# A change to a kernel

A Trainium2 kernel in raw Bass. Each change is traced through the code before it is run; then its result is given, and at the end why.

## The inputs

From the reference program:

~~~python
D_MODEL = 1024
BATCH = 1
SEQ = 256
DEPTH = 2
MEM_LEN = 256
N_BRANCHES = 4
MIX_WIDTH = D_MODEL // N_BRANCHES
HEAD_DIM = 64
MIX_HEADS = MIX_WIDTH // HEAD_DIM
NSA_CMP_LEN = 32
NSA_CMP_STRIDE = 16
NSA_SLC_LEN = 64
NSA_TOP_N = 8
NSA_WINDOW = 512
Q_BLOCK = 128
FORCE_BONUS = 1e4
N_BUCKETS = 32
MAX_DISTANCE = 128
RET_CHUNK = 128
ROPE_BASE = 10000.0
RET_NORM_EPS = 1e-5
RWKV_DECAY_LORA = 32
RWKV_AAA_LORA = 32
RWKV_GATE_LORA = 64
RWKV_GN_EPS = 64e-5
RWKV_SIZES = (MIX_WIDTH, MIX_WIDTH, MIX_WIDTH, RWKV_DECAY_LORA, RWKV_AAA_LORA, RWKV_GATE_LORA)
RWKV_COLS = sum(RWKV_SIZES)
CONV_WIDTH = 3
XA_HEADS = 4
XA_HEAD_DIM = D_MODEL // XA_HEADS
D_FF = 4 * D_MODEL
IN_SIZES = (MIX_WIDTH, 6 * HEAD_DIM, 3 * MIX_HEADS, 4 * MIX_WIDTH, RWKV_COLS, 3 * MIX_WIDTH, N_BRANCHES * D_MODEL)
IN_COLS = sum(IN_SIZES)
RMS_EPS = 1e-6
NEG_INF = -1e30
N_EVEN = (DEPTH + 1) // 2
N_ODD = DEPTH // 2
EPS = 1e-6
LRU_WIDTH = D_MODEL // 2
LRU_BLOCKS = 8
CONV_W = 4
LRU_C = 8.0
def setup_inputs(seed=0):
    out = dict(first_inputs(seed))
    for name, value in second_inputs(seed + 1).items():
        if name != "x":
            out[name + "_2"] = value
    return out
def setup_inputs(seed=0):
    import zlib
    import numpy as np
    out = dict(_drawn_inputs(seed))
    spreads = {}
    factors = {'nsa_cmp_pe': 5.785,
     'ret_norm_g': 5.321,
     'rwkv_w2': 3.366,
     'rwkv_a0': 2.883,
     'rwkv_k_k': 5.744,
     'rwkv_k_a': 4.569,
     'rwkv_ln_g': 5.78,
     'rwkv_ln_b': 6.197,
     'ln_xa_pre': 2.961,
     'ln_xa_post': 2.781,
     'ln_mlp_pre': 3.108,
     'ln_mlp_post': 3.304,
     'norm_mix_2': 6.098,
     'norm_ffn_2': 5.494,
     'norm_final_2': 8.184,
     'ev_conv_b_2': 6.596,
     'ev_ga_w_2': 3.684,
     'ev_ga_b_2': 27.174,
     'ev_gx_b_2': 8.0,
     'ev_f_b_2': 62.812,
     'od_gate_b_2': 8.0,
     'od_head_norm_2': 25.347}
    for name, (base, spread) in spreads.items():
        noise = np.random.default_rng([zlib.crc32(name.encode()), seed]).standard_normal(out[name].shape)
        drawn = base * np.exp(spread * noise) if base else spread * noise
        out[name] = jnp.asarray(drawn.astype(out[name].dtype))
    for name, factor in factors.items():
        out[name] = (out[name] * factor).astype(out[name].dtype)
    return out
~~~

## The kernel

This version passes the check below. Parts that the changes do not touch are left out, as marked.

~~~python
import math
from contextlib import ExitStack
import numpy as np
import concourse.bass as bass
from concourse import mybir
F32 = mybir.dt.float32
U32 = mybir.dt.uint32
I32 = mybir.dt.int32
ALU = mybir.AluOpType
ACT = mybir.ActivationFunctionType
AX = mybir.AxisListType.X
P = 128
D = 1024
T = 256
NT = T // P
KD = D // P
DEPTH = 2
HD = 64
H = 4
MW = H * HD
CH = 64
NC = T // CH
# ... lines 23 to 31 stand in the diff
NEXP = 8
BIG, SMALL = 128, 64
PAIRS = NEXP // 2
STEP = 256
UPS = FFE // STEP
LEVELS = [2, 4, 8, 16, 32, 64]
# ... lines 38 to 41 left out
    half = NBUCKET // 2
# ... lines 43 to 49 left out
PARAMS = dict([(n, DEPTH * KD) for n in GAINS] + [("peT", DEPTH * CMP_LEN), ("muT", DEPTH * 7)] + [(n, DEPTH * 2) for n in VECS]
              + [("convw", DEPTH * 6), ("convw2", 16)] + [(n, 4) for n in VEC2]
              + [("fb", 1), ("routw", KD * NEXP), ("gw2", 512), ("w2s", DEPTH * MW), ("a2s", DEPTH * MW), ("g2s", DEPTH * MW),
                 ("retg", DEPTH * MW), ("lng", DEPTH * MW), ("lnb", DEPTH * MW)])
PARAM_AT = dict(zip(PARAMS, np.cumsum([0] + list(PARAMS.values())).tolist()))
PARAM_W = sum(PARAMS.values())
GAIN_W = len(GAINS) * DEPTH * KD
def slabs_of(n):
    return [(c, min(c + 512, n)) for c in range(0, n, 512)]
IN_SLABS = ([(0, KS0), (KS0, RET0), (RET0, RET0 + 512), (RET0 + 512, RWKV0), (CONV0, CONV0 + 512), (CONV0 + 512, GATE0),
# ... lines 60 to 63 left out
def start_of(slabs, c0):
    return sum((c1 - b0) * D for b0, c1 in slabs[:[b for b, _ in slabs].index(c0)])
def tiled(w, slabs):
    return np.concatenate([w[:, c0:c1].reshape(KD, P, c1 - c0).transpose(1, 0, 2).ravel() for c0, c1 in slabs])
def stepped(w):
    return np.ascontiguousarray(w.reshape(KD, P, -1, STEP).transpose(2, 1, 0, 3)).reshape(-1, P, KD * STEP)
def in_twos(w):
# ... lines 71 to 77 stand in the diff
    return np.concatenate([lora, k, r, v], axis=1)
def by_parity(w, axis):
    shape = w.shape
    w = w.reshape(shape[:axis] + (2, 2, HD) + shape[axis + 1:])
    return np.ascontiguousarray(np.swapaxes(w, axis, axis + 1)).reshape(shape)
def laid_out(inputs):
    f = {n: np.asarray(v) for n, v in inputs.items()}
    o = {"x": f["x"], "mem": f["mem"]}
    o["w_in"] = np.stack([tiled(front(f["w_in"][l]), IN_SLABS) for l in range(DEPTH)])
    for n in ("w_mix_out", "xa_wq", "xa_wkv", "xa_wo", "ev_w_out_2", "od_w_out_2"):
        o[n] = np.stack([tiled(w, slabs_of(w.shape[1])) for w in f[n]])
# ... lines 89 to 95 stand in the diff
    o["mlp_w1"] = np.stack([in_twos(stepped(w)) for w in f["mlp_w1"]])
    o["ev_ffn_w13"] = np.concatenate([stepped(f["ev_ffn_w1_2"][0]), stepped(f["ev_ffn_w3_2"][0])], axis=2)
    o["od_exp_w13"] = np.stack([np.concatenate([stepped(f["od_exp_w1_2"][0][e]), stepped(f["od_exp_w3_2"][0][e])], axis=2) for e in range(NEXP)])
    for n in ("mlp_w2", "ev_ffn_w2_2", "od_exp_w2_2"):
        w = f[n] if n != "od_exp_w2_2" else f[n][0]
        o[n] = np.ascontiguousarray(w.reshape(w.shape[0], -1, 2, P, D).transpose(0, 1, 3, 2, 4)).reshape(w.shape[0], -1, P, 2 * D)
# ... lines 102 to 104 left out
    for n in GAINS:
        p[n] = f[n].reshape(DEPTH, KD, P).transpose(2, 0, 1)
    p["peT"] = f["nsa_cmp_pe"].transpose(2, 0, 1)
    p["muT"] = rwkv_order(f["rwkv_mu"]).reshape(DEPTH, 7, P).transpose(2, 0, 1)
    for n in VECS:
        p[n] = f[n].reshape(DEPTH, 2, P).transpose(2, 0, 1)
    p["convw"] = f["conv_w"].reshape(DEPTH, 3, 2, P).transpose(3, 0, 1, 2)
    p["convw2"] = f["ev_conv_w_2"][0].reshape(4, 4, P).transpose(2, 0, 1)
    for n in VEC2:
        p[n] = f[n][0].reshape(4, P).T
    p["fb"] = f["ev_f_b_2"].T
    p["routw"] = f["od_router_2"][0].reshape(KD, P, NEXP).transpose(1, 0, 2)
    p["gw2"] = f["od_gate_w2_2"][0]
    for n, src, row in (("w2s", "rwkv_w2", 0), ("a2s", "rwkv_a2", 32), ("g2s", "rwkv_g2", HD)):
        p[n] = np.zeros((P, DEPTH, MW), np.float32)
        p[n][row:row + f[src].shape[1]] = (by_parity(f[src], 2) if n == "g2s" else f[src]).transpose(1, 0, 2)
    for n, src in (("retg", f["ret_norm_g"]), ("lng", by_parity(f["rwkv_ln_g"], 1)), ("lnb", by_parity(f["rwkv_ln_b"], 1))):
        p[n] = np.broadcast_to(src, (P, DEPTH, MW))
    params = np.zeros((P, PARAM_W), np.float32)
    for n, v in p.items():
        params[0:v.shape[0], PARAM_AT[n]:PARAM_AT[n] + PARAMS[n]] = v.reshape(v.shape[0], -1)
# ... lines 126 to 131 left out
    o["bias"] = np.ascontiguousarray(table.reshape(NT, P, T, 2, 2).transpose(1, 0, 4, 3, 2)).reshape(P, -1)
# ... lines 133 to 138 left out
    o["lru_gate_w"] = gd.reshape(P, -1)
# ... lines 140 to 177 left out
        self.sem = ctx.enter_context(nc.semaphore(name))
# ... lines 179 to 185 left out
def build(nc, a, out):
# ... lines 187 to 193 left out
    def sem(name):
        return count_of(name).sem
    def value(s, count):
        return count if loop.reg is None else loop.reg * s.per_round + count
    def up(name, by=1):
        s = count_of(name)
        s.posted += by
        if loop.reg is not None:
            loop.touched[(s, "")] = s.per_round
        return by
    def at(name):
        return value(count_of(name), count_of(name).posted)
    def due(who, name, by=1):
        s = count_of(name)
        s.taken[who] = s.taken.get(who, 0) + by
        if loop.reg is not None:
            loop.touched[(s, who)] = s.per_round
        return value(s, s.taken[who])
# ... lines 212 to 229 left out
    with ctx:
# ... lines 231 to 241 left out
        work = sb("work", [P, 16 * UNIT])
        cst = sb("cst", [P, C_W])
        resets = sb("resets", [P, HC, CH])
        ps = ctx.enter_context(nc.psum_tensor("ps", [P, 8, 512], F32))
        stat = sb("stat", [P, 64])
        st2 = sb("st2", [P, 64])
        def U(n, units=1, off=0, size=None, parts=P):
            size = units * UNIT if size is None else size
            return work[0:parts, n * UNIT + off:n * UNIT + off + size]
        def banks(b, n=1, parts=P):
            return ps[0:parts, b:b + n, :].rearrange("p b c -> p (b c)")
        ident = cst[:, C_IDENT:C_IDENT + 128]
# ... lines 254 to 258 left out
        def param(name, pattern, parts=P, **sizes):
# ... lines 260 to 279 left out
        load, key, by_size, rank_f = (fbT[:, 6688 + 8 * i:6696 + 8 * i] for i in range(4))
# ... lines 281 to 322 left out
        def halves_of(n, half=0):
# ... lines 324 to 405 left out
        class Ring:
# ... lines 407 to 410 left out
            def load(self, sp, parts, end=None):
                n, b = self.loaded, self.loaded % len(self.bufs)
                self.loaded += 1
                self.ends.append(end or (self.used, 1))
                if n >= len(self.bufs):
                    name, by = self.ends[n - len(self.bufs)]
                    sp.wait_ge(sem(name), due("sp", name, by))
                full = f"{self.name}_full{b}"
                for dst, src in parts:
                    sp.dma_start(dst(self.bufs[b]), src).then_inc(sem(full), up(full, 16))
            def take(self, pe, parts=1):
                b = self.taken % len(self.bufs)
                self.taken += 1
                full = f"{self.name}_full{b}"
                pe.wait_ge(sem(full), due("pe", full, 16 * parts))
                return self.bufs[b]
        ringA, ringB = (Ring(n, [buf[:, i, :] for i in range(2)]) for n, buf in (("slabA", slabA), ("slabB", slabB)))
        up_rings = (Ring("up_a", [slabA[:, 0, :], slabA[:, 1, :]], "up_a"), Ring("up_b", [fbT[:, 0:4096]], "up_b"))
        down_rings = (Ring("down_a", [slabB[:, 0, :], slabB[:, 1, :]], "down_a"), Ring("down_b", [fbT[:, 4096:6144]], "down_b"))
        def block_of(w, start, width, parts=P):
            return bass.AP(tensor=w.tensor, offset=w.offset + start, ap=[[width, parts], [1, width]])
        def cols(w, slabs, c0):
            n = dict(slabs)[c0] - c0
            return (lambda s: s[:, 0:KD * n]), block_of(w, start_of(slabs, c0), KD * n)
# ... lines 435 to 443 left out
        def _(sp):
            def linear(w, n, ends, first=0):
                for c0, end in zip(range(first, n, 512), ends):
                    ringA.load(sp, [cols(w, slabs_of(n), c0)], end)
            def groups(n):
                return "proj_ready", n
            def whole(s):
                return s
            def ffn_steps(steps, gated, w13, w2, last=None):
                for n in range(steps + 1):
                    if n < steps and gated:
                        ringA.load(sp, [(whole, w13[n])], ("hidden_psum", 2) if n < plain_steps(gated) else ("up_products", 4))
                    elif n < steps and n % 2 == 0:
                        ringA.load(sp, [(whole, w13[n // 2])], ("hidden_psum", 4) if n < plain_steps(gated) else ("up_products", 4))
                    if n:
                        ringB.load(sp, [(whole, w2[n - 1])], last if n == steps else None)
            for t in range(NT):
                sp.dma_start(x[:, t, :], a["x"][0, t * P:(t + 1) * P, :]).then_inc(sem(f"x_loaded{t}"), up(f"x_loaded{t}", 16))
                if t == 0:
                    sp.dma_start(cst[:, 0:C_RMASK], a["consts"][:, 0:C_RMASK]).then_inc(sem("ident_loaded"), up("ident_loaded", 16))
# ... lines 464 to 472 stand in the diff
                    for half in range(2):
                        ringA.load(sp, [cols(w, IN_SLABS, GATE0 + m * D + half * 512)], groups(4) if (i, half) == (3, 0) else None)
                        if half == 0:
                            ringB.load(sp, [(whole, a["w_branch"][l, m])], ("side_psum", KD))
                rows = (None, ("rows_psum", 2))
                linear(a["w_mix_out"][l], D, rows)
                of_last_gates = 2
                for c0, n in ((0, of_last_gates + 2), (512, 4)):
                    ringA.load(sp, [cols(a["xa_wkv"][l], slabs_of(2 * D), c0)], groups(n))
                linear(a["xa_wq"][l], D, 2 * [groups(4)])
                linear(a["xa_wkv"][l], 2 * D, 2 * [groups(4)], first=D)
# ... lines 484 to 486 left out
            for (c0, _), n in zip(EVEN_SLABS, (1, 2, 2, 4, 4, 2)):
                ringA.load(sp, [cols(a["ev_w_in_2"], EVEN_SLABS, c0)], groups(n))
            linear(a["ev_w_out_2"][0], D, sums)
            ffn_steps(FF2 // STEP, True, a["ev_ffn_w13"], a["ev_ffn_w2_2"][0])
            for (c0, _), n in zip(ODD_SLABS, (1, 2, 2, 2, 2, 2, 2)):
                ringA.load(sp, [cols(a["od_w_in_2"], ODD_SLABS, c0)], groups(n))
            linear(a["od_w_out_2"][0], D, sums)
            sp.wait_ge(sem("experts_ranked"), due("sp", "experts_ranked"))
            of = {}
            def id_of(g, side):
                r = g // UPS + PAIRS * side
                if r not in of:
                    of[r] = sp.value_load(expert[:, r:r + 1], min_val=0, max_val=NEXP - 1)
                return of[r]
            def up_slab(g, side):
                if g < PAIRS * UPS:
                    up_rings[side].load(sp, [(whole, a["od_exp_w13"][bass.ds(id_of(g, side), 1), g % UPS, :, :].rearrange("e p n -> p (e n)"))])
            def down_slab(g, side):
                if g < PAIRS * UPS:
                    down_rings[side].load(sp, [(whole, a["od_exp_w2_2"][bass.ds(id_of(g, side), 1), g % UPS, :, :].rearrange("e p n -> p (e n)"))])
# ... lines 507 to 515 left out
            for t in (1, 0):
                sp.wait_ge(sem("result_rows"), due("sp", "result_rows"))
                sp.dma_start(out[0, t * P:(t + 1) * P, :], x[:, t, :]).then_inc(sem("result_out"), up("result_out", 16))
            sp.wait_ge(sem("result_out"), due("sp", "result_out", 32))
# ... lines 520 to 522 left out
        def _(pool):
            def row(ap1, parts):
                return bass.AP(tensor=ap1.tensor, offset=ap1.offset, ap=[[0, parts], [1, ap1.shape[0]]])
# ... lines 526 to 538 left out
            with nc.allow_non_contiguous_dma(reason="rows for every partition"):
# ... lines 540 to 556 left out
                pool.wait_ge(sem("nsa_done"), due("pool", "nsa_done", DEPTH))
# ... lines 558 to 562 left out
        def _(pe):
# ... lines 564 to 569 left out
            def group(pieces):
                g = proj["pe"]
                proj["pe"] += 1
                if proj["held"] == PROJ:
                    pe.wait_ge(sem("proj_free"), due("pe", "proj_free"))
                else:
                    proj["held"] += 1
                for lhs, rhs, rows, c0, n in pieces:
                    for k in range(KD):
                        last = mm(ps[0:rows, g % PROJ, c0:c0 + n], lhs(k), rhs(k), start=(k == 0), stop=(k == KD - 1))
                last.then_inc(sem("proj_ready"), up("proj_ready"))
# ... lines 581 to 588 left out
                    pe.wait_ge(sem("proj_free"), due("pe", "proj_free"))
# ... lines 590 to 608 left out
            def chT(slab, n, c0, width, dst=0):
                v = kview(slab, n)
                return (lambda k: v[:, k, c0:c0 + width]), (lambda k: hT[:, k, :]), width, dst, T
            def rowsof(slab, n, c0, width, t, dst=0, src=None):
                v, s = kview(slab, n), (hT if src is None else src)
                return (lambda k: s[:, k, t * P:(t + 1) * P]), (lambda k: v[:, k, c0:c0 + width]), P, dst, width
# ... lines 615 to 625 left out
            def split_groups(groups, then_T):
                first = proj["pe"]
                for g in range(first, first + len(groups)):
                    if proj["held"] == PROJ:
                        pe.wait_ge(sem("proj_free"), due("pe", "proj_free"))
                    else:
                        proj["held"] += 1
                proj["pe"] += len(groups)
                for t in range(NT):
# ... lines 635 to 637 left out
                    for g, pieces in enumerate(groups, first):
                        for p, (lhs, rhs, rows, c0, n) in enumerate(pieces):
                            for k in range(KD):
                                if g == first and p == 0 and k == KD // 2:
                                    take_hT(1)
                                last = mm(ps[0:rows, g % PROJ, c0 + t * P:c0 + (t + 1) * P], lhs(k), hT[:, k, t * P:(t + 1) * P], start=(k == 0), stop=(k == KD - 1))
# ... lines 644 to 654 left out
                last.then_inc(sem("weightsT_psum"), up("weightsT_psum"))
            def nsa(l):
                qT = U(2, size=512).rearrange("p (c t) -> p c t", c=2)
                kT = U(3, off=512, size=512).rearrange("p (b t) -> p b t", b=2)
                vr = U(4, size=256).rearrange("p (t c) -> p t c", t=NT)
                s = ringA.take(pe)
# ... lines 661 to 686 stand in the diff
                    n = NCMP if kind == 0 else (t + 1) * P
                    for h in range(H):
                        r = slice(HD * (h % 2), HD * (h % 2 + 1))
                        last = mm(ps[:, 4 + h % 2, h // 2 * n:(h // 2 + 1) * n],
                                  qT[r, h // 2, t * P:(t + 1) * P], kcT[r] if kind == 0 else kT[r, kind - 1, 0:n], start=True, stop=True)
                    last.then_inc(sem("scores"), up("scores"))
                nsa_scores(0)
                for i in range(3 * NT):
                    t, kind = i // 3, i % 3
                    next_inputs(i)
                    softmax_turn(NCMP if kind == 0 else (t + 1) * P)
# ... lines 698 to 701 left out
                    for h in range(H):
                        o = ps[HD * (h % 2):HD * (h % 2 + 1), 3, (h // 2) * T + t * P:(h // 2) * T + (t + 1) * P]
                        q = h % 2 * 2 + h // 2
                        if kind == 0:
                            last = mm(o, vc, PT[0:NCMP, q * P:(q + 1) * P], start=(t == 0 and h < 2), stop=False, skip_group_check=True)
                        else:
                            for s2 in range(t + 1):
                                last = mm(o, vr[:, s2, (kind - 1) * HD:kind * HD], PT[:, ((t + 1) * q + s2) * P:((t + 1) * q + s2 + 1) * P],
                                          start=False, stop=(kind == 2 and t == 1 and s2 == 1), skip_group_check=True)
                    last.then_inc(sem("attn_out"), up("attn_out"))
            def next_inputs(i):
                if i % 2 == 0:
                    side["slab"] = ringA.take(pe)
                s = side["slab"]
                if i < 4:
                    group([rowsof(s, 512, 0, 512, i % 2)])
                elif i < 6:
                    group([chT(s, 512, 256 * (i % 2) + P * j, P, T * j) for j in range(2)])
                else:
                    group([chT(s, 256, P * j, P, T * j) for j in range(2)])
            def rwkv_inputs(i):
                if i % 4 == 0:
                    side["slab"] = ringA.take(pe)
                n = 512 if i < 4 else CONV0 - RWKV0 - 512
                group([chT(side["slab"], n, P * (i % 4), P)])
# ... lines 727 to 898 left out
                pe.wait_ge(sem("proj_free"), due("pe", "proj_free", proj["held"]))
# ... lines 900 to 906 left out
                    pe.wait_ge(sem("proj_free"), due("pe", "proj_free"))
# ... lines 908 to 961 left out
                        pe.wait_ge(sem("proj_free"), due("pe", "proj_free"))
# ... lines 963 to 997 left out
                pe.wait_ge(sem("proj_free"), due("pe", "proj_free", proj["held"]))
# ... lines 999 to 1418 left out
            def turn_spread(parts):
                pe.wait_ge(sem("pick_gates"), due("pe", "pick_gates", len(parts) * NT))
# ... lines 1421 to 1515 left out
        def _(act):
            def A(o, i, f=ACT.Copy, **kw):
                nc.scalar.activation(o, i, f, **kw).then_inc(sem("act_order"), up("act_order"))
                act.wait_ge(sem("act_order"), at("act_order"))
            def take():
                act.wait_ge(sem("proj_ready"), due("act", "proj_ready"))
                b = proj["act"] % PROJ
                proj["act"] += 1
                return ps[:, b, :]
            def side_gates(n):
                for u in range(gated["act"], gated["act"] + n):
# ... lines 1527 to 1531 left out
                    nc.scalar.activation(half[:, T:2 * T], ps[:, side_bank(u), T:2 * T], ACT.Copy).then_inc(sem("side_gate"), up("side_gate"))
# ... lines 1533 to 1537 left out
            def paired_gates():
                while proj["act"] % PROJ != gate_pairs[0] % PROJ:
                    proj["act"] += 1
                for i, u in enumerate(gate_pairs):
                    for c in (slice(0, 4), slice(4, 7)):
                        nc.scalar.activation(gate_products(i)[:, c, :], take()[:, 0:(c.stop - c.start) * P].rearrange("p (c t) -> p c t", t=P), ACT.Copy).then_inc(sem("proj_free"), up("proj_free"))
                        act.wait_ge(sem("proj_free"), at("proj_free"))
# ... lines 1545 to 1549 left out
                    for j in range(2):
# ... lines 1551 to 1553 left out
                        nc.scalar.activation(half[:, T:2 * T], ps[:, b, j * T:(j + 1) * T], ACT.Copy).then_inc(sem(done), up(done))
                        act.wait_ge(sem(done), at(done))
                        nc.scalar.activation(half[:, 0:T], gate_joined(i)[:, 2 * j:2 * j + 2, :].rearrange("p q t -> p (q t)"), ACT.Sigmoid).then_inc(sem("side_gate"), up("side_gate"))
# ... lines 1557 to 1563 left out
            def two_heads(dst, h, p, scale=1.0, done=True):
                A(dst[:, h, :], p[0:HD, 0:T], scale=scale)
                nc.scalar.activation(dst[:, h + 1, :], p[HD:P, 0:T], ACT.Copy, scale=scale).then_inc(sem("proj_free"), up("proj_free"))
                act.wait_ge(sem("proj_free"), at("proj_free"))
            def load_root():
                A(stat[:, 60:61], stat[:, 60:61], ACT.Sqrt)
            def mean_square(rows, m):
                A(U(12), rows, ACT.Square, accum_out=m)
# ... lines 1572 to 1592 left out
            drained = list(range(DEPTH + 1))
            def ffn_products(steps, gated):
# ... lines 1595 to 1600 left out
                for i in range(plain_steps(gated), steps):
                    for w in range(1 + gated):
                        p = products_in(i, w, gated)
                        for part, c in enumerate((slice(0, 4), slice(4, 7))):
                            act.wait_ge(sem("up_products"), due("act", "up_products"))
                            nc.scalar.activation(p[:, c, :], ps[:, up_bank(i, w, part, steps), 0:(c.stop - c.start) * P].rearrange("p (c t) -> p c t", t=P), ACT.Copy).then_inc(sem("products_out"), up("products_out"))
# ... lines 1607 to 1612 left out
                    if i == steps - 2:
                        act.wait_ge(sem("slabB_used"), accumulated)
                        nc.scalar.activation(U(12, size=512), ps[:, 1, :], ACT.Copy).then_inc(sem("products_out"), up("products_out"))
# ... lines 1616 to 1621 left out
            for l in range(DEPTH):
# ... lines 1623 to 1628 left out
                vr = U(4, size=256).rearrange("p (t c) -> p t c", t=NT)
                def columns(dst):
                    nc.scalar.activation(dst, take()[:, 0:T], ACT.Copy).then_inc(sem("proj_free"), up("proj_free"))
                    act.wait_ge(sem("proj_free"), at("proj_free"))
                for i in range(2):
                    columns(qT[:, i, :])
# ... lines 1635 to 1651 stand in the diff
                qk, vg = (U(i).rearrange("p (t c) -> p t c", t=NT) for i in (6, 7))
                def next_inputs(i):
                    p, dst = take(), qk[:, i, :] if i < 2 else U(14 + (i - 4) // 2, off=512 * (i % 2), size=512)
                    if i in (2, 3):
                        A(vg[:, i - 2, 0:MW], p[:, 0:MW])
                        nc.scalar.activation(vg[:, i - 2, MW:2 * MW], p[:, MW:2 * MW], ACT.Silu).then_inc(sem("proj_free"), up("proj_free"))
                        act.wait_ge(sem("proj_free"), at("proj_free"))
                    else:
                        nc.scalar.activation(dst, p, ACT.Copy).then_inc(sem("proj_free"), up("proj_free"))
                        act.wait_ge(sem("proj_free"), at("proj_free"))
                for t in range(NT):
                    for kind, n in enumerate((NCMP, (t + 1) * P, (t + 1) * P)):
                        softmax(n)
                        next_inputs(3 * t + kind)
                nc.scalar.activation(stat[:, 60:61], stat[:, 60:61], ACT.Copy).then_inc(sem("ret_inputs"), up("ret_inputs"))
                act.wait_ge(sem("ret_inputs"), at("ret_inputs"))
                next_inputs(6)
                nc.scalar.activation(stat[:, 60:61], stat[:, 60:61], ACT.Copy).then_inc(sem("conv_inputs"), up("conv_inputs"))
                act.wait_ge(sem("conv_inputs"), at("conv_inputs"))
                act.wait_ge(sem("rwkv_z_cleared"), due("act", "rwkv_z_cleared"))
                for i in range(7):
# ... lines 1673 to 1675 left out
                    if i in (3, 6):
                        nc.scalar.activation(stat[:, 60:61], stat[:, 60:61], ACT.Copy).then_inc(sem("rwkv_inputs"), up("rwkv_inputs"))
# ... lines 1678 to 1680 left out
                A(lora[0:32], lora[0:32], ACT.Tanh)
                nc.scalar.activation(lora[HD:P], lora[HD:P], ACT.Sigmoid).then_inc(sem("rwkv_lora"), up("rwkv_lora"))
                act.wait_ge(sem("rwkv_lora"), at("rwkv_lora"))
                act.wait_ge(sem("rwkv_lora_psum"), due("act", "rwkv_lora_psum"))
                for b, name, dst in ((4, "rwkv_w0", rw_w), (5, "rwkv_a0", rw_a)):
                    for hp in range(2):
                        done = "rwkv_sigmoids" if b == 5 and hp else "act_order"
                        nc.scalar.activation(dst[:, hp, :], ps[:, b, hp * T:(hp + 1) * T], ACT.Sigmoid, bias=vecs[name][:, l, hp:hp + 1]).then_inc(sem(done), up(done))
# ... lines 1689 to 1691 left out
                A(rw_before, rw_before, ACT.Exp)
                A(rw_factor, rw_factor, ACT.Exp)
                A(rw_up, rw_cs, ACT.Exp)
# ... lines 1695 to 1705 left out
                for i in range(2):
                    nc.scalar.activation(xk[:, 2 * i:2 * i + 2, :].rearrange("p c t -> p (c t)"), take(), ACT.Copy).then_inc(sem("proj_free"), up("proj_free"))
                    act.wait_ge(sem("proj_free"), at("proj_free"))
                for u in range(cross_units):
# ... lines 1710 to 1713 left out
                    for c in (slice(0, 4), slice(4, 7)):
                        if u > 1 and c.start == 0:
                            act.wait_ge(sem("unit_taken"), due("act", "unit_taken"))
                        nc.scalar.activation(unit_products(u)[:, c, :], take()[:, 0:(c.stop - c.start) * P].rearrange("p (c t) -> p c t", t=P), ACT.Copy).then_inc(sem("proj_free"), up("proj_free"))
                        act.wait_ge(sem("proj_free"), at("proj_free"))
                    units_out.append(count_of("proj_free").posted)
                act.wait_ge(sem("unit_taken"), due("act", "unit_taken", 2))
                for t in range(NT):
                    act.wait_ge(sem("cross_out_psum"), due("act", "cross_out_psum"))
                    nc.scalar.activation(xo[:, :, t * P:(t + 1) * P], banks(2 * t, 2).rearrange("p (c t) -> p c t", c=KD), ACT.Copy).then_inc(sem("cross_out"), up("cross_out"))
# ... lines 1724 to 1730 left out
            nc.scalar.activation(U(2, off=0, size=256, parts=8), take()[0:8, 0:T], ACT.Identity, bias=fb[:, 0:1]).then_inc(sem("proj_free"), up("proj_free"))
            act.wait_ge(sem("proj_free"), at("proj_free"))
            act.wait_ge(sem("lru_pad"), due("act", "lru_pad"))
            for i in range(2):
                nc.scalar.activation(xr[:, 2 * i:2 * i + 2, 3:T + 3], take().rearrange("p (c t) -> p c t", c=2), ACT.Copy).then_inc(sem("proj_free"), up("proj_free"))
                act.wait_ge(sem("proj_free"), at("proj_free"))
            for i in range(2):
                nc.scalar.activation(yr[:, 2 * i:2 * i + 2, :].rearrange("p c t -> p (c t)"), take(), ACT.Copy).then_inc(sem("proj_free"), up("proj_free"))
                act.wait_ge(sem("proj_free"), at("proj_free"))
            nc.scalar.activation(stat[:, 60:61], stat[:, 60:61], ACT.Copy).then_inc(sem("even_inputs"), up("even_inputs"))
# ... lines 1741 to 1749 left out
            nc.scalar.activation(U(2, off=768, size=256, parts=8), U(2, off=768, size=256, parts=8), ACT.Ln, bias=1.0).then_inc(sem("lru_exp"), up("lru_exp"))
# ... lines 1751 to 1754 left out
            for w, n in enumerate(("ev_ga_b_2", "ev_gx_b_2")):
                for c in range(4):
                    done = "lru_sigmoids" if w and c == 3 else "act_order"
                    nc.scalar.activation(lru[w][:, c * T:(c + 1) * T], banks(4 + 2 * w, 2)[:, c * T:(c + 1) * T], ACT.Sigmoid, bias=vec2[n][:, c:c + 1]).then_inc(sem(done), up(done))
# ... lines 1759 to 1771 left out
            for t in range(NT):
                nc.scalar.activation(fv[:, t, :], take(), ACT.Copy).then_inc(sem("proj_free"), up("proj_free"))
                act.wait_ge(sem("proj_free"), at("proj_free"))
            nc.scalar.activation(stat[:, 60:61], stat[:, 60:61], ACT.Copy).then_inc(sem("even_inputs"), up("even_inputs"))
# ... lines 1776 to 1782 left out
            def fox_turned(g):
                act.wait_ge(sem("fox_turned"), due("act", "fox_turned"))
                n = 512 * (g // 2 + 1)
                nc.scalar.activation(fox_PT(g), banks(6, 2)[:, 512 * (g == 1):512 * (g == 1) + n], ACT.Copy).then_inc(sem("fox_PT"), up("fox_PT"))
                act.wait_ge(sem("fox_PT"), at("fox_PT"))
            def fox_columns(t):
                act.wait_ge(sem("fox_out_psum"), due("act", "fox_out_psum"))
                nc.scalar.activation(merged[:, 4:8, t * P:(t + 1) * P], ps[:, 3, :].rearrange("p (c t) -> p c t", c=4), ACT.Copy).then_inc(sem("fox_out"), up("fox_out"))
# ... lines 1791 to 1805 left out
            nc.scalar.activation(U(15, off=0, size=256, parts=16), take()[0:16, 0:T], ACT.Copy).then_inc(sem("proj_free"), up("proj_free"))
            act.wait_ge(sem("proj_free"), at("proj_free"))
            nc.scalar.activation(stat[:, 60:61], stat[:, 60:61], ACT.Copy).then_inc(sem("gla_inputs"), up("gla_inputs"))
            act.wait_ge(sem("gla_inputs"), at("gla_inputs"))
            def columns_in(dst, i, sc):
                nc.scalar.activation(dst[:, 2 * i:2 * i + 2, :].rearrange("p c t -> p (c t)"), take(), ACT.Copy, scale=sc).then_inc(sem("proj_free"), up("proj_free"))
                act.wait_ge(sem("proj_free"), at("proj_free"))
            def rows_in(dst, i, f):
                half, t = i // 2, i % 2
                nc.scalar.activation(dst[:, t, 512 * half:512 * (half + 1)], take(), f).then_inc(sem("proj_free"), up("proj_free"))
                act.wait_ge(sem("proj_free"), at("proj_free"))
# ... lines 1817 to 1838 left out
            nc.scalar.activation(stat[:, 60:61], stat[:, 60:61], ACT.Copy).then_inc(sem("gla_v"), up("gla_v"))
# ... lines 1840 to 1859 left out
            with act.If(fullest <= 8 * BIG):
# ... lines 1861 to 1866 left out
                for g in range(1, PAIRS * UPS):
                    act.wait_ge(sem("up_products"), due("act", "up_products"))
                    nc.scalar.activation(products_a[:, 0:4, :], ps[:, 0, 0:4 * P].rearrange("p (c n) -> p c n", n=P), ACT.Copy).then_inc(sem("products_out"), up("products_out"))
# ... lines 1870 to 1874 left out
                    nc.scalar.activation(products_a[:, 4:7, :], ps[:, 0, 0:3 * P].rearrange("p (c n) -> p c n", n=P), ACT.Copy).then_inc(sem("products_out"), up("products_out"))
# ... lines 1876 to 1887 left out
        def _(dve):
            v = nc.vector
            def V(ins):
                ins.then_inc(sem("dve_order"), up("dve_order"))
                dve.wait_ge(sem("dve_order"), at("dve_order"))
# ... lines 1893 to 1902 left out
            def copy(o, i):
                V(v.tensor_copy(o, i))
# ... lines 1905 to 2018 left out
            def ffn_products(steps, gated):
# ... lines 2020 to 2048 left out
                def combine(i, w, d, done="dve_order"):
                    p = products_in(i, w, gated)
                    both = U(2, off=512, size=2 * P).rearrange("p (c t) -> p c t", c=2)
                    dve.wait_ge(sem("products_out"), due("dve", "products_out", 2))
                    add(d[:, 0:4:3, :], p[:, 1:4:2, :], p[:, 0:1, :].broadcast_to([P, 2, P]))
                    add(both, p[:, 2:5:2, :], d[:, 3:4, :].broadcast_to([P, 2, P]))
                    add(d[:, 1:3, :], both, p[:, 5:7, :])
                    v.tensor_tensor(d[:, 3, :], both[:, 1, :], p[:, 2, :], ALU.add).then_inc(sem(done), up(done))
# ... lines 2057 to 2111 left out
                hidden(i, "hidden_ready")
                first_tokens()
                if gated:
                    up_sums(i + 1, 1)
                second_tokens()
                if gated:
# ... lines 2118 to 2123 stand in the diff
            dve.wait_ge(sem("gains_loaded"), due("dve", "gains_loaded", 16))
            for t in range(NT):
                dve.wait_ge(sem(f"x_loaded{t}"), due("dve", f"x_loaded{t}", 16))
                norm_rows(x, hrows, t)
                norm_columns(gT["ln_mix_pre"][:, 0, :], hT, t)
            for l in range(DEPTH):
                if l == 0:
# ... lines 2131 to 2137 stand in the diff
                        norm_rows(mem, U(10, 2).rearrange("p (n d) -> p n d", n=NT), t, 4)
                dve.wait_ge(sem("cmp_inputs"), due("dve", "cmp_inputs"))
                for c in range(2):
                    win = kT[:, c, :].rearrange("p (n l) -> p n l", l=CMP_STRIDE)
                    for half in range(2):
                        r = slice(half * CMP_STRIDE, (half + 1) * CMP_STRIDE)
                        done = "cmp_windows" if c and half else "dve_order"
                        v.tensor_tensor(X[HD * half:HD * (half + 1), c, :, :], win[:, half:half + NCMP, :], peT[:, l, r].unsqueeze(1).broadcast_to([HD, NCMP, CMP_STRIDE]), ALU.add).then_inc(sem(done), up(done))
                        dve.wait_ge(sem(done), at(done))
                if l == 0:
# ... lines 2148 to 2155 stand in the diff
                    dve.wait_ge(sem("bias_table"), due("dve", "bias_table", 16))
                    dve.wait_ge(sem("decay_loaded"), due("dve", "decay_loaded", 16))
                g3 = U(4, off=512, size=24).rearrange("p (t c a b) -> p t a c b", t=NT, c=2, a=2)
                for t in range(NT):
                    for kind, n in enumerate((NCMP, (t + 1) * P, (t + 1) * P)):
                        def gate():
# ... lines 2162 to 2165 left out
                        softmax(n, HD ** -0.5, bias[:, t, :, :, CMP_LEN - 1::CMP_STRIDE] if kind == 0 else bias[:, t, :, :, 0:n], gate, after="attn_out" if t or kind else None)
# ... lines 2167 to 2195 left out
                def head_norm(o3, src, n, eps, parts, tmp3):
                    m, q = st2[0:parts, 32:32 + n], st2[0:parts, 48:48 + n]
                    red(m, src, ALU.add)
                    ts(m, m, 1.0 / HD, None, ALU.mult)
                    sub(o3, src, m.unsqueeze(2).broadcast_to([parts, n, HD]))
# ... lines 2201 to 2203 left out
                    mul(o3, o3, q.unsqueeze(2).broadcast_to([parts, n, HD]))
# ... lines 2205 to 2218 left out
                V(v.memset(cu[:, :, 0:2], 0.0))
# ... lines 2220 to 2226 left out
                def lerp(c0, c1, done):
# ... lines 2228 to 2349 left out
                    dve.wait_ge(sem("proj_free"), units_out.pop(0))
# ... lines 2351 to 2367 left out
                    dve.wait_ge(sem("proj_free"), units_out.pop(0))
# ... lines 2369 to 2522 left out
            parts = gla_cs.rearrange("p h (n a t) -> p (h n) a t", n=NT, a=2)
# ... lines 2524 to 2648 left out
            with dve.If(fullest <= 8 * BIG):
# ... lines 2650 to 2664 left out
                def take_slots(p, first, bank, n):
                    dve.wait_ge(sem("slots_a_psum"), due("dve", "slots_a_psum", n))
                    src, ks = slots_psum(bank, n), slice(first, first + 2 * n)
                    gains = gain[:, ks, :].rearrange("p (b k) o -> p b k o", k=2)
                    then(v.tensor_tensor(slots_a(p)[:, ks, :].rearrange("p (b k) c -> p b k c", k=2), src[:, :, :, 0:BIG], gains.broadcast_to([P, n, 2, BIG]), ALU.mult))
                    v.tensor_tensor(slots_b(p)[:, ks, :].rearrange("p (b k) c -> p b k c", k=2), src[:, :, :, BIG:BIG + SMALL], gains.broadcast_to([P, n, 2, SMALL]), ALU.mult).then_inc(sem("slots_a"), up("slots_a"))
# ... lines 2671 to 2804 left out
            with dve.Else():
# ... lines 2806 to 2808 left out
                v.tensor_copy(U(4, off=64, size=T, parts=NEXP), ps[0:NEXP, 1, 0:T]).then_inc(sem("router_T"), up("router_T"))
# ... lines 2810 to 2833 left out
def kernel(**inputs):
# ... lines 2835 to 2842 left out
    for key, value in arrays.items():
        args[key[3:]] = nc.dram_tensor(key, value.shape, _mybir.dt.from_np(value.dtype), kind="ExternalInput").ap()
# ... lines 2845 to 2848 left out
~~~

## The check

Each version is built for the chip and then run in the instruction-level simulator with its race detector on. The run must end, and the outputs must be finite and agree with the reference within bounds. A version can fail by a data race, a semaphore race, a deadlock, NaN or inf, wrong values, a read of memory that it has not written, or a refusal by the build. The simulator fills memory that was never written with NaN and refuses most reads of bytes that still belong to an earlier tile. The race detector takes semaphore waits and drains, with what follows from them, as order. Queue order serves between TensorE's matmuls and transposes, except in the row-tile case below; on another engine it does not order a compute instruction's write after an earlier compute instruction's read, whatever the distance. It also counts as data races, when nothing orders them, two engines on one PSUM bank and 32-partition quadrant, reads included; two matmuls from different row tiles of one tiling mode into one bank and quadrant; and two Pool instructions in which different Q7 cores both read or both write the same 16 partitions, the cores being counted from each operand's start partition. A wait on an engine's compute instruction covers its earlier compute instructions. Most reads of SBUF or PSUM bytes last written under another tensor's name are refused, padding included.

## Change 1, to the kernel above

~~~diff
--- before.py
+++ after.py
@@ -23,9 +23,10 @@
 HC = H * NC
 UNIT = 1024
 Q0, KV0, G0, RET0, RWKV0, CONV0, GATE0 = np.cumsum([0, MW, 8 * HD, 3 * H, 4 * MW, 3 * MW + 128, 3 * MW]).tolist()
-VS0, KS0 = KV0 + 2 * HD, KV0 + 3 * HD
+KS0, VS0 = KV0 + 2 * HD, KV0 + 6 * HD
 CMP_LEN, CMP_STRIDE = 32, 16
 NCMP = (T - CMP_LEN) // CMP_STRIDE + 1
+CMP_ROWS = 32
 NBUCKET = 32
 NEG = -1e30
 FF1, FF2, FFE = 4096, 2816, 3584
@@ -71,7 +72,7 @@
     return np.ascontiguousarray(w.reshape(-1, 2, P, KD * STEP).transpose(0, 2, 1, 3)).reshape(-1, P, 2 * KD * STEP)
 def front(w):
     q, kc, vc, ks, vs, kw, vw, rest = np.split(w, [MW + HD * i for i in range(7)], axis=1)
-    w = np.concatenate([q, kc, vc, vs, ks, ks, kw, kw, vw, rest], axis=1)
+    w = np.concatenate([q, kc, vc, ks, ks, kw, kw, vs, vw, rest], axis=1)
     return np.concatenate([w[:, :RWKV0], rwkv_order(w[:, RWKV0:CONV0]), w[:, CONV0:]], axis=1)
 def rwkv_order(w):
     r, k, v, lora = np.split(w, [MW, 2 * MW, 3 * MW], axis=1)
@@ -89,7 +90,7 @@
     o["ev_w_in_2"] = tiled(f["ev_w_in_2"][0], EVEN_SLABS)
     o["od_w_in_2"] = tiled(f["od_w_in_2"][0], ODD_SLABS)
     cw = f["nsa_cmp_w"].reshape(DEPTH, 2, 2, CMP_STRIDE, HD, HD).transpose(0, 2, 4, 1, 3, 5).reshape(DEPTH, P, 2, CMP_STRIDE, HD)
-    o["nsa_cmp_w"] = np.concatenate([np.concatenate([cw[:, :, 0], cw[:, :, 0]], axis=3).reshape(DEPTH, P, -1), cw[:, :, 1].reshape(DEPTH, P, -1)], axis=2)
+    o["nsa_cmp_w"] = np.concatenate([cw[:, :, 0], cw[:, :, 1]], axis=3).reshape(DEPTH, P, -1)
     wb = f["w_branch"].copy()
     wb[:, 2] = by_parity(wb[:, 2], 1)
     o["w_branch"] = np.ascontiguousarray(wb.reshape(DEPTH, 4, 2, P, D).transpose(0, 1, 3, 2, 4)).reshape(DEPTH, 4, P, 2 * D)
@@ -464,9 +465,9 @@
             sp.dma_start(prm[:, 0:GAIN_W], a["params"][:, 0:GAIN_W]).then_inc(sem("gains_loaded"), up("gains_loaded", 16))
             for l in range(DEPTH):
                 w = a["w_in"][l]
-                for c0, n in ((0, 4), (KS0, 3)):
-                    ringA.load(sp, [cols(w, IN_SLABS, c0)], groups(n))
-                ringA.load(sp, [(lambda s: s[:, 0:3 * CMP_STRIDE * HD], a["nsa_cmp_w"][l])], ("cmp_psum", 1))
+                for c0 in (0, KS0):
+                    ringA.load(sp, [cols(w, IN_SLABS, c0)], groups(3))
+                ringA.load(sp, [(lambda s: s[:, 0:2 * CMP_STRIDE * HD], a["nsa_cmp_w"][l])], ("cmp_psum", 1))
                 for c0, n in ((RET0, 2), (RET0 + 512, 2), (CONV0, 2), (CONV0 + 512, 1), (RWKV0, 4), (RWKV0 + 512, 3)):
                     ringA.load(sp, [cols(w, IN_SLABS, c0)], groups(n))
                 for i, m in enumerate(SIDE):
@@ -661,26 +662,27 @@
                 split_groups([[chT(s, KS0, c0, P)] for c0 in (Q0, Q0 + P, KV0)], hrows)
                 if l == 0:
                     pe.wait_ge(sem("consts_loaded"), due("pe", "consts_loaded", 16))
-                group([rowsof(s, KS0, VS0, HD, t, HD * t) for t in range(NT)])
                 n = RET0 - KS0
                 s = ringA.take(pe)
                 group([chT(s, n, 0, P)])
                 group([chT(s, n, P, P)])
-                group([rowsof(s, n, 2 * P, n - 2 * P, t, P * t) for t in range(NT)])
+                group([rowsof(s, n, VS0 - KS0, RET0 - VS0, t, (RET0 - VS0) * t) for t in range(NT)])
                 if l == 0:
                     norm_T(U(10, 2).rearrange("p (n d) -> p n d", n=NT))
                 cw = ringA.take(pe)
-                ck = cw[:, 0:CMP_STRIDE * P].rearrange("p (l e) -> p l e", l=CMP_STRIDE)
-                cv = cw[:, CMP_STRIDE * P:CMP_STRIDE * (P + HD)].rearrange("p (l e) -> p l e", l=CMP_STRIDE)
-                X = U(5, size=2 * NCMP * CMP_STRIDE).rearrange("p (c n l) -> p c n l", c=2, l=CMP_STRIDE)
+                ckv = cw[:, 0:CMP_STRIDE * P].rearrange("p (l e) -> p l e", l=CMP_STRIDE)
+                both = U(5, size=2 * CMP_ROWS * CMP_STRIDE).rearrange("p (m l) -> p m l", l=CMP_STRIDE)
                 pe.wait_ge(sem("cmp_windows"), due("pe", "cmp_windows"))
                 for i in range(CMP_STRIDE):
-                    mm(ps[:, 3, 0:NCMP], ck[:, i, :], X[:, 0, :, i], start=(i == 0), stop=(i == CMP_STRIDE - 1))
-                for i in range(CMP_STRIDE):
-                    last = mm(ps[0:NCMP, 3, 64:64 + HD], X[:, 1, :, i], cv[:, i, :], start=(i == 0), stop=(i == CMP_STRIDE - 1))
+                    last = mm(ps[0:CMP_ROWS + NCMP, 3, 0:P], both[:, 0:CMP_ROWS + NCMP, i], ckv[:, i, :], start=(i == 0), stop=(i == CMP_STRIDE - 1))
                 last.then_inc(sem("cmp_psum"), up("cmp_psum"))
                 kcT = U(4, off=256, size=NCMP)
                 vc = U(4, off=320, size=HD, parts=NCMP)
+                kc_rows = U(4, off=384, size=HD, parts=NCMP)
+                pe.wait_ge(sem("cmp_rows"), due("pe", "cmp_rows"))
+                for half in range(2):
+                    last = mm(ps[HD * half:HD * (half + 1), 7, 0:NCMP], kc_rows, ident[0:NCMP, 0:NCMP], start=True, stop=True)
+                last.then_inc(sem("cmp_turned"), up("cmp_turned"))
                 pe.wait_ge(sem("cmp_ready"), due("pe", "cmp_ready"))
                 def nsa_scores(i):
                     t, kind = i // 3, i % 3
@@ -1635,17 +1637,15 @@
                 two_heads(U(3, parts=HD, size=512).rearrange("p (b t) -> p b t", b=2), 0, take())
                 nc.scalar.activation(stat[:, 60:61], stat[:, 60:61], ACT.Copy).then_inc(sem("cmp_inputs"), up("cmp_inputs"))
                 act.wait_ge(sem("cmp_inputs"), at("cmp_inputs"))
-                nc.scalar.activation(vr[:, :, 0:HD], take()[:, 0:2 * HD].rearrange("p (t c) -> p t c", t=NT), ACT.Copy).then_inc(sem("proj_free"), up("proj_free"))
-                act.wait_ge(sem("proj_free"), at("proj_free"))
                 if l == 0:
                     act.wait_ge(sem("mem_loaded"), due("act", "mem_loaded", 16))
                     for t in range(NT):
                         mean_square(mem[:, t, :], stat[:, 4 + t:5 + t])
                 for i in range(2):
                     columns(kT[:, i, :])
-                p = take()[:, 0:2 * P].rearrange("p (t c) -> p t c", t=NT)
-                A(vr[:, :, HD:P], p[:, :, 0:HD])
-                nc.scalar.activation(U(4, off=512, size=24).rearrange("p (t c) -> p t c", t=NT), p[:, :, HD:HD + 12], ACT.Sigmoid).then_inc(sem("proj_free"), up("proj_free"))
+                p = take()[:, 0:NT * (RET0 - VS0)].rearrange("p (t c) -> p t c", t=NT)
+                A(vr[:, :, :], p[:, :, 0:P])
+                nc.scalar.activation(U(4, off=512, size=24).rearrange("p (t c) -> p t c", t=NT), p[:, :, P:P + 12], ACT.Sigmoid).then_inc(sem("proj_free"), up("proj_free"))
                 act.wait_ge(sem("proj_free"), at("proj_free"))
                 nc.scalar.activation(stat[:, 60:61], stat[:, 60:61], ACT.Copy).then_inc(sem("nsa_inputs"), up("nsa_inputs"))
                 act.wait_ge(sem("nsa_inputs"), at("nsa_inputs"))
@@ -2118,6 +2118,7 @@
                     gate_of(i + 1)
                 hidden(i + 1, "hidden_ready")
             V(v.memset(stat[:, :], 0.0))
+            V(v.memset(U(5), 0.0))
             V(v.memset(resets[:, :, :], 1.0))
             v.memset(resets[:, :, 0:1], 0.0).then_inc(sem("cleared"), up("cleared"))
             dve.wait_ge(sem("cleared"), at("cleared"))
@@ -2131,7 +2132,7 @@
                     dve.wait_ge(sem("consts_loaded"), due("dve", "consts_loaded", 16))
                     dve.wait_ge(sem("params_loaded"), due("dve", "params_loaded", 16))
                 kT = U(3, parts=HD, size=512).rearrange("p (b t) -> p b t", b=2)
-                X = U(5, size=2 * NCMP * CMP_STRIDE).rearrange("p (c n l) -> p c n l", c=2, l=CMP_STRIDE)
+                X = U(5, size=2 * CMP_ROWS * CMP_STRIDE).rearrange("p (c n l) -> p c n l", c=2, l=CMP_STRIDE)[:, :, 0:NCMP, :]
                 if l == 0:
                     mem = merged[:, :, :].rearrange("p k t -> p (k t)").rearrange("p (n d) -> p n d", n=NT)
                     for t in range(NT):
@@ -2148,8 +2149,11 @@
                     for t in range(NT):
                         norm_columns(None, memT, t)
                 dve.wait_ge(sem("cmp_psum"), due("dve", "cmp_psum"))
-                copy(U(4, off=256, size=NCMP), ps[:, 3, 0:NCMP])
-                v.tensor_copy(U(4, off=320, size=HD, parts=NCMP), ps[0:NCMP, 3, 64:64 + HD]).then_inc(sem("cmp_ready"), up("cmp_ready"))
+                v.tensor_copy(U(4, off=384, size=HD, parts=NCMP), ps[0:NCMP, 3, 0:HD]).then_inc(sem("cmp_rows"), up("cmp_rows"))
+                dve.wait_ge(sem("cmp_rows"), at("cmp_rows"))
+                copy(U(4, off=320, size=HD, parts=NCMP), ps[CMP_ROWS:CMP_ROWS + NCMP, 3, HD:2 * HD])
+                dve.wait_ge(sem("cmp_turned"), due("dve", "cmp_turned"))
+                v.tensor_copy(U(4, off=256, size=NCMP), ps[:, 7, 0:NCMP]).then_inc(sem("cmp_ready"), up("cmp_ready"))
                 dve.wait_ge(sem("cmp_ready"), at("cmp_ready"))
                 dve.wait_ge(sem("nsa_inputs"), due("dve", "nsa_inputs"))
                 if l == 0:
~~~

### Trace

**Step 1. The hunks in order.**
- Constants: `KS0` becomes KV0+128 = 384 and `VS0` becomes KV0+384 = 640; `CMP_ROWS = 32` is new.
- `front`: column order becomes q, kc, vc, ks, ks, kw, kw, vs, vw, rest.
- `nsa_cmp_w`: k and v weights are joined per l, 2048 columns instead of 3072.
- SP: the first two slabs each end on `groups(3)`; the cmp slab loads 2·16·64 columns.
- PE: the separate vs group goes; the last group is 140 wide per t. One compression chain writes bank 3, and two matmuls turn kc into bank 7. Semaphores `cmp_rows` and `cmp_turned` and buffer `kc_rows` are new.
- ACT: the vs take goes; one copy fills all of `vr`.
- DVE: memset of U(5); X gets pitch 32; the evacuation becomes three copies.

**Step 2. Columns.** Do the indices agree with the data? The split yields q, kc, vc, ks, vs, kw, vw, rest. In the new order q is 0–255, kc 256, vc 320, ks twice 384–511, kw twice 512–639, vs 640, vw 704, gates 768–779, with RET0 = 780. The first slab is 384 wide, and `c0 in (Q0, Q0 + P, KV0)` covers 0, 128 and 256. The second is 396 wide (8·396 = 3168 of a 4096 slab buffer). `chT(s, n, 0, P)` gives ks doubled, `chT(s, n, P, P)` gives kw doubled, and `VS0 - KS0` = 256 starts vs. The width is 140 and two pieces take 280 of 512 columns. The second piece's start clears the bits of a chain already finished, so its data stays. These agree.

**Step 3. Weights and windows.** `cw[:, :, 0]` has shape (DEPTH, 128, 16, 64). Joining on axis 3 gives (16, 128) per partition, which `"p (l e) -> p l e"` with l=16 reads as e 0–63 for k and 64–127 for v. The DMA takes 2048 columns, as wide as the array.

X is (c, 32, 16) cut to 15 windows; `both` is m = 32c + n. For i = 0, 7 and 15, the stationary is `both[:, 0:47, i]`, 47 columns at step 16, and the moving operand is 128 columns. Rows 0–14, columns 0–63 are kc; rows 32–46, columns 64–127 are vc. DVE reads exactly `ps[0:NCMP, 3, 0:HD]` and `ps[CMP_ROWS:CMP_ROWS + NCMP, 3, HD:2 * HD]`. The cross products are unused.

**Step 4. The gap rows m = 15–31.** Who writes elements 240–511 of U(5)? For layer 0, `V(v.memset(U(5), 0.0))` covers all 128 partitions and 1024 columns before any window. Without it those stationary columns would be NaN, though only in output rows that nobody reads. In layer 1 they hold leftovers of layer 0 under the same tensor name `work`. A stationary column affects only its own output row, so kept values are untouched.

Is that read ordered? PE waits on `cmp_windows`, a DVE increment that follows DVE's wait on ACT's `cmp_inputs`. Earlier DVE and ACT writes are therefore covered. Whether anything else writes U(5) at start-up, by DMA or Pool, is in lines left out; the old X already used its first 480 columns.

**Step 5. The wider footprint, columns 480–751.** Could a later writer run ahead of PE's read? DVE waits for `cmp_psum`, on the chain's last matmul. ACT meanwhile writes U(3), U(4), U(12) and `stat` in the printed lines, and its softmax needs scores issued after `cmp_ready`. Nothing printed touches this range early.

**Step 6. Evacuation handshake.** DVE: wait `cmp_psum`; copy to `U(4, off=384)` with +1 `cmp_rows`; copy vc; wait `cmp_turned`; copy bank 7 with +1 `cmp_ready`. PE: +1 `cmp_psum`; wait `cmp_rows`; two matmuls, the second +1 `cmp_turned`; wait `cmp_ready`. In layer 0 the values are 1, 1, 1, 1 and in layer 1 they are 2. Each has one poster, and no wait precedes what it needs, so there is no cycle. `cmp_ready` covers the earlier vc copy.

U(4) holds vr 0–255, kcT 256–270, vc 320–383, kc_rows 384–447 and gates 512–535, with no overlap among the printed users.

**Step 7. Operand rules of the turn.** The stationary is `kc_rows` [15, 64], the moving is `ident[0:15, 0:15]`, and the output is 64 partitions at 0 and at 64. The result is kc transposed in both halves, which scores need as `kcT[r]`. Both matmuls start at SBUF partition 0, hence one row tile, and their outputs lie in different quadrants. The Trainium skill on TensorE ties the column tile to the output's start partition, at 0/32/64/96; 64 qualifies. The DVE copy from PSUM partition 32 to SBUF partition 0 starts on a quadrant; PSUM reads need only element alignment. The identity is loaded at t = 0 of the x loads; PE's wait on it is unprinted, but row transposes run before.

**Step 8. Bank 7 conflicts.** The Trainium skill on PSUM makes any two engines on one bank and quadrant a collision, reads included. Who might still be in bank 7? `norm_T` of mem at layer 0 may use it; its reader is DVE's `norm_columns(None, memT, t)`, which stands before `cmp_psum` and so before `cmp_rows`, on which PE waits. ACT's takes go to banks `% PROJ`. Attention accumulates in bank 3 while `group` rotates, so PROJ is at most 3. Next, `softmax_turn` may write bank 7, but after PE's wait on `cmp_ready`, posted by the very copy that reads it. Bank 3's next writer, the attention output, is behind the same wait.

**Step 9. The removed group's counts.** PE posts 3 + 3 `proj_ready`; SP takes 3 + 3; ACT takes two columns, two_heads, two columns and one last, six in all, with six `proj_free`. The rotation phase shifts by one per layer. `paired_gates` aligns itself with `gate_pairs[0] % PROJ`, a built-time value; PE's own alignment is left out. Waits on `proj["held"]` and `units_out` are counted as built, so they follow the shift.

**Step 10. vr readers.** `A(vr[:, :, :], p[:, :, 0:P])` fills vs at 0–63 and vw at 64–127, matching `(kind - 1) * HD`. The vs half is now written later, yet before `nsa_inputs`, on which DVE waits before its first softmax; PE's products follow that softmax. The gates come from 128–139 of each t, matching the width 140.

**Step 11. Weighing.** No fault was found. The riskiest new access is the stationary read of `both[:, 0:47, i]` across rows no window writes; the U(5) memset and the `cmp_windows` wait close it. Next is bank 7, closed by `cmp_rows` and `cmp_ready`. What remains is unseen: the bank phase shift and other users of U(4) 384–447 or U(5). The forecast is that the version passes.

Verdict before the run: it passes the check (chance of passing: 87 in 100).

### Result

The version passed the check. It also gave the right result on a Trainium2 chip.

## Why change 1 passed

A near version read memory that it had not written, or went out of bounds:

~~~text
RuntimeError: Attempt to read data for sbuf tensor work (id: 13) accessed memory that's partially uninitialized
~~~

From that version to this one:

~~~diff
--- before.py
+++ after.py
@@ -2119,4 +2119,5 @@
                 hidden(i + 1, "hidden_ready")
             V(v.memset(stat[:, :], 0.0))
+            V(v.memset(U(5), 0.0))
             V(v.memset(resets[:, :, :], 1.0))
             v.memset(resets[:, :, 0:1], 0.0).then_inc(sem("cleared"), up("cleared"))
~~~

The compression chain now reads one wide stationary operand, `both[:, 0:CMP_ROWS + NCMP, i]`: 47 rows of pitch 16. The windows fill only rows 0 to 14 and 32 to 46, because DVE's X is cut by `[:, :, 0:NCMP, :]`. Rows 15 to 31, elements 240 to 511 of U(5), belong to no window, yet every one of the 16 matmuls loads them.

In layer 0 the printed line that gives those bytes a value is `V(v.memset(U(5), 0.0))`. It covers 128 partitions and 1024 columns at DVE's start. DVE posts `cmp_windows` later in its own stream, and PE waits on it before the chain, so the memset is ordered too.

The near version differs by that line alone, and its run stopped on a read of `work` that was "partially uninitialized". The message names the tensor but not the instruction; the reader is likely this stationary load.

The rule comes from the check's statement and the message: a matmul operand's read of unwritten memory, like this one, is refused, whether or not the result is used. The code shows that the products are not used. Output rows 15 to 31 of bank 3 are skipped by `ps[0:NCMP, 3, 0:HD]` and `ps[CMP_ROWS:CMP_ROWS + NCMP, 3, HD:2 * HD]`. What the near version would do on a chip was not run.

The trace in hindsight. The forecast was right. Step 4 decided it: it found the gap rows 15 to 31, elements 240 to 511, and the memset and wait that close them.

Step 4 is false in the consequence it gives: "Without it those stationary columns would be NaN, though only in output rows that nobody reads". The near version's run ended at the read itself, before any output row mattered.

The other counts recount correctly: 640, 140, 396, 47, 751 and six takes.

Step 8 guessed at `norm_T` and `softmax_turn` in bank 7, and step 9 rested on left-out lines for PE's bank phase in `paired_gates`. The pass shows no conflict or wrong value there in the simulator, and the chip run gave the right result.

To carry over. When separate operands are merged into one wider matmul operand with padding between its parts, check who writes the padding before the first read, even where the output rows it feeds are discarded.
